# A change to a kernel

A Trainium2 kernel in raw Bass. Each change is traced through the code before it is run; then its result is given, and at the end why.

## The inputs

From the reference program:

~~~python
D_MODEL = 1024
BATCH = 1
SEQ = 512
DEPTH = 2
DEC_BATCH = 8
DEC_SEQ = 8
PAST_LEN = 4096
PAGE_SIZE = 128
D_MIX = D_MODEL
D_HALF = D_MIX // 2
LRU_HEADS = 8
LRU_HEAD_DIM = D_HALF // LRU_HEADS
LRU_CONV = 4
RG_C = 8.0
SC_CONV = 3
FFN_CONV = 3
D_FF = 2816
N_IN = 5 * D_HALF
EPS = 1e-6
kernel_name = "hybrid_rglru_shortconv_convffn_step"
_drawn_inputs = setup_inputs
def setup_inputs(seed: int = 0) -> dict:
    key = jax.random.key(seed)
    ks = iter(jax.random.split(key, 40))
    nrm = lambda shape, s: jax.random.normal(next(ks), shape, jnp.float32) * s
    d = {}
    d["x_prompt"] = nrm((BATCH, SEQ, D_MODEL), 1.0)
    d["x_sample"] = nrm((DEC_BATCH, DEC_SEQ, D_MODEL), 1.0)
    d["c_prompt"] = nrm((BATCH, D_MODEL), 1.0)
    d["c_sample"] = nrm((DEC_BATCH, D_MODEL), 1.0)
    d["state_lru_h"] = nrm((DEPTH, DEC_BATCH, D_HALF), 0.5)
    d["state_lru_conv"] = nrm((DEPTH, DEC_BATCH, LRU_CONV - 1, D_HALF), 0.5)
    d["state_sc_conv"] = nrm((DEPTH, DEC_BATCH, SC_CONV - 1, D_HALF), 0.5)
    d["state_ffn_conv"] = nrm((DEPTH, DEC_BATCH, FFN_CONV - 1, D_FF), 0.5)
    d["w_ada"] = nrm((DEPTH, D_MODEL, 6 * D_MODEL), 0.5 * D_MODEL ** -0.5)
    d["b_ada"] = nrm((DEPTH, 6 * D_MODEL), 0.01)
    d["norm1_g"] = 1.0 + nrm((DEPTH, D_MODEL), 0.01)
    d["norm2_g"] = 1.0 + nrm((DEPTH, D_MODEL), 0.01)
    d["w_in"] = nrm((DEPTH, D_MODEL, N_IN), D_MODEL ** -0.5)
    d["lru_conv_w"] = nrm((DEPTH, LRU_CONV, D_HALF), LRU_CONV ** -0.5)
    d["lru_conv_b"] = nrm((DEPTH, D_HALF), 0.01)
    d["lru_wa"] = nrm((DEPTH, LRU_HEADS, LRU_HEAD_DIM, LRU_HEAD_DIM), LRU_HEAD_DIM ** -0.5)
    d["lru_ba"] = nrm((DEPTH, D_HALF), 0.01)
    d["lru_wx"] = nrm((DEPTH, LRU_HEADS, LRU_HEAD_DIM, LRU_HEAD_DIM), LRU_HEAD_DIM ** -0.5)
    d["lru_bx"] = nrm((DEPTH, D_HALF), 0.01)
    u = jax.random.uniform(next(ks), (DEPTH, D_HALF), jnp.float32, 0.9, 0.999)
    a0 = u ** (1.0 / RG_C)
    d["lru_lambda"] = jnp.log(a0) - jnp.log1p(-a0)
    d["sc_conv_w"] = nrm((DEPTH, SC_CONV, D_HALF), SC_CONV ** -0.5)
    d["w_out"] = nrm((DEPTH, D_MIX, D_MODEL), D_MIX ** -0.5)
    d["ffn_w_up"] = nrm((DEPTH, D_MODEL, 2 * D_FF), D_MODEL ** -0.5)
    d["ffn_conv_w"] = nrm((DEPTH, FFN_CONV, D_FF), FFN_CONV ** -0.5)
    d["ffn_w_down"] = nrm((DEPTH, D_FF, D_MODEL), D_FF ** -0.5)
    d["final_g"] = 1.0 + nrm((D_MODEL,), 0.01)
    return d
def setup_inputs(seed=0):
    import zlib
    import numpy as np
    out = dict(_drawn_inputs(seed))
    spreads = {}
    factors = {'norm1_g': 3.772,
     'norm2_g': 26.719,
     'lru_ba': 43.319,
     'lru_bx': 30.467,
     'final_g': 31.062,
     'lru_conv_b': 4.554}
    for name, (base, spread) in spreads.items():
        noise = np.random.default_rng([zlib.crc32(name.encode()), seed]).standard_normal(out[name].shape)
        drawn = base * np.exp(spread * noise) if base else spread * noise
        out[name] = __import__('jax').numpy.asarray(drawn.astype(out[name].dtype))
    for name, factor in factors.items():
        out[name] = (out[name] * factor).astype(out[name].dtype)
    return out
~~~

## The kernel

This version passes the check below. Parts that the changes do not touch are left out, as marked.

~~~python
from contextlib import ExitStack
import concourse.bass as bass
from concourse import mybir
F32 = mybir.dt.float32
F32R = mybir.dt.float32r
ALU = mybir.AluOpType
ACT = mybir.ActivationFunctionType
P = 128
EPS = 1e-6
RG_C = 8.0
def hybrid_trunk_kernel(nc, a, o):
    L, D = a["w_ada"].shape[:2]
    SEQ = a["x_prompt"].shape[1]
    NB, TS = a["x_sample"].shape[:2]
    DH = a["lru_lambda"].shape[1]
    DFF = a["ffn_conv_w"].shape[2]
    HD = a["lru_wa"].shape[2]
    KX, KH, KF = D // P, DH // P, DFF // P
    HALF = (SEQ + NB * TS) // 2
    HP, HB = SEQ // 2, NB // 2
    HS = HALF - HP
    TOK = 2 * HALF
    PADS = 3
    SB0, SW = PADS + SEQ, PADS + TS
    PADW = SB0 + NB * SW
    NJ = 1 + NB
# ... lines 27 to 30 left out
    V_FW, V_SH, V_SLC, V_SSC, V_SF, V_SP, V_NSP, VN = 108, 174, 206, 302, 366, 718, 722, 726
    VT = [(0, 108, 4, 0), (1, 98, 4, 108), (2, 96, 4, 206), (3, 64, 4, 302),
          (4, 128, 5, 0), (5, 128, 5, 128), (6, 96, 5, 256)]
    N_LCS, N_SCS, N_HS, N_LCP, N_SCP, N_HP, N_FP, N_FS, NN = 0, 96, 160, 192, 204, 212, 216, 260, 612
    NST = [(0, 96), (96, 96), (192, 68), (260, 128), (388, 128), (516, 96)]
# ... lines 36 to 40 left out
    T_UP, T_DN = [28, 52, 76], [44, 68, 88]
    TL, PL = 96, 48
    MOD_SH1, MOD_G1, MOD_SH2, MOD_SC2, MOD_G2 = 0, 16, 24, 32, 40
    MOD_SC1 = 8
    with ExitStack() as ctx:
        def sb(name, shape, dt=F32):
            return ctx.enter_context(nc.sbuf_tensor(name, shape, dt))
        def sem(name):
            return ctx.enter_context(nc.semaphore(name))
        X = sb("X", [P, KX, 2, HALF])
        NH = sb("norm_hi", [P, KX, 2, HALF], F32R)
        NL = sb("norm_lo", [P, KX, 2, HALF], F32R)
        MH = sb("mid_hi", [P, 8, 2, HALF], F32R)
        ML = sb("mid_lo", [P, 8, 2, HALF], F32R)
        RAW = sb("w_raw", [P, 2, 8, 256])
        WH = sb("w_hi", [P, 2, 8, 256], F32R)
        WL = sb("w_lo", [P, 2, 8, 256], F32R)
        AW = sb("ada_w", [P, 2048])
        CT = sb("silu_c", [P, KX, 32])
        VEC = sb("vec", [P, L, VN])
        CUR = sb("vec_now", [P, VN])
        MOD = sb("mod", [P, 6 * KX, NJ])
        GS = sb("gain", [P, KX, NJ])
        BNEXT = sb("bias_next", [P, 16])
        ADS = sb("ada_rows", [P, 512])
        BLK = sb("gate_w", [P, 2, KH, P])
        IDN = sb("ident", [P, P])
        ONE = sb("ones", [P, P])
        AVG = sb("avg", [P, 1])
        EPST = sb("eps", [P, 1])
        STD = sb("std", [P, 6])
        RST = sb("rstd", [P, 6])
        FG = sb("final_gain", [P, KX])
        NS = sb("new_states", [P, NN])
        SMALL = sb("small", [P, 160])
        XTMP = sb("x_tmp", [P, 2, NST_])
        WORK = sb("work", [P, 15 * PADW])
        def wk(i):
            return WORK[:, i * PADW:(i + 1) * PADW]
        CIN = [wk(0), wk(1)]
        XC = [wk(2 + c) for c in range(KH)]
        Z = [wk(6 + c) for c in range(KH)]
        TR, TI, TT = wk(10), wk(11), wk(12)
        HID = [wk(13), wk(14)]
# ... lines 85 to 95 stand in the diff
        B_R, B_I, B_MISC, B_ADA = 4, 5, 6, 7
        def halves(t):
            return t[:, 0:TOK].rearrange("p (h n) -> p h n", h=2)
        def pr(t3):
            return t3[:, :, 0:HP]
        def sm(t3):
            return t3[:, :, HP:HALF].rearrange("p h (b t) -> p h b t", t=TS)
        def pp(t):
            return t[:, PADS:SB0].rearrange("p (h n) -> p h n", h=2)
        def spad(t):
            return t[:, SB0:PADW].rearrange("p (b n) -> p b n", b=NB)
        def sp4(t):
            return t[:, SB0:PADW].rearrange("p (h b n) -> p h b n", h=2, b=HB)[:, :, :, PADS:SW]
        def slot(s):
            return PS[:, 2 * s:2 * s + 2, 0:HALF]
        def perseq(v):
            return v.rearrange("p (h b u) -> p h b u", h=2, u=1).broadcast_to([P, 2, HB, TS])
        def token_tiles():
            return [(i, i // 2, (i % 2) * P, P) if i < 4 else (i, i - 4, HP, HS) for i in range(6)]
        tile_done = sem("tile_done")
        psum_free = [sem("psum_free0"), sem("psum_free1")]
        raw_full = [sem("raw_full0"), sem("raw_full1")]
        hi_done, lo_done = sem("hi_done"), sem("lo_done")
        ada_w_full, ada_slices = sem("ada_w_full"), sem("ada_slices")
        ada_rows_ready, ada_cols_done, mod_ready = sem("ada_rows_ready"), sem("ada_cols_done"), sem("mod_ready")
        blk_full, gate_done, gate_read, xc_ready = sem("blk_full"), sem("gate_done"), sem("gate_read"), sem("xc_ready")
        lru_act, m2_ready, scan_ready = sem("lru_act"), sem("m2_ready"), sem("scan_ready")
        conv_out, gelu_out = sem("conv_out"), sem("gelu_out")
        lru_prod, prod_hi, mid_ready = sem("lru_prod"), sem("prod_hi"), sem("mid_ready")
        norm_f, norm_hi, norm_ready = sem("norm_f"), sem("norm_hi_ready"), sem("norm_ready")
        x_ready, sq_ready, acc_ready = sem("x_ready"), sem("sq_ready"), sem("acc_ready")
        stat_done, std_ready, diag_ready, rs_done = sem("stat_done"), sem("std_ready"), sem("diag_ready"), sem("rs_done")
        ns_ready, ns_rows, ns_out = sem("ns_ready"), sem("ns_rows"), sem("ns_out")
        dve_step, act_step, pool_step = sem("dve_step"), sem("act_step"), sem("pool_step")
        c_in, v_in, x_in, ident_ready = sem("c_in"), sem("v_in"), sem("x_in"), sem("ident_ready")
        c_cols, c_sig, c_ready, v_cols, v_ready = sem("c_cols"), sem("c_sig"), sem("c_ready"), sem("v_cols"), sem("v_ready")
# ... lines 132 to 137 stand in the diff
            return l * TL + t + 5
        def read(l, t):
            return l * (TL // 2) + t // 2 + 2
        @block.sync
        def _(sp):
            for r, src in ((0, a["c_prompt"]), (8, a["c_sample"])):
                src = src.rearrange("b (k p) -> (b k) p", p=P)
                sp.dma_start(VROW[r:r + src.shape[0], 14, :], src).then_inc(c_in, 16)
            sp.dma_start(VROW[72:80, 14, :], a["final_g"].rearrange("(k p) -> k p", p=P)).then_inc(c_in, 16)
            sp.dma_start(XROW[:, 0:4, :], a["x_prompt"][0].rearrange("(a p) n -> p a n", p=P)).then_inc(x_in, 16)
# ... lines 148 to 153 stand in the diff
                sp.dma_start(RAW[:, s, 0:src.shape[1], :], src).then_inc(raw_full[s], 16)
            with sp.Fori(0, L) as l:
# ... lines 156 to 181 left out
        def _(pool):
# ... lines 183 to 190 left out
            def ada_load(n, l, r, k):
                chunk = l * KX + k
                pool.wait_ge(ada_slices, n + 1)
# ... lines 194 to 201 stand in the diff
                for m, w in enumerate(("lru_wa", "lru_wx")):
                    for q in range(2):
                        src = a[w][bass.ds(l, 1)].rearrange("o (c q) i j -> q i (o c) j", q=2)[q]
                        pool.dma_start(BLK[q * HD:(q + 1) * HD, m, :, q * HD:(q + 1) * HD], src).then_inc(blk_full, 16)
# ... lines 206 to 210 left out
        def _(pe):
            T = nc.tensor
# ... lines 213 to 237 stand in the diff
                pe.wait_ge(ada_rows_ready, m)
                for q in range(4):
                    last = T.transpose(PS[:, B_MISC, q * P:(q + 1) * P], ADS[:, q * P:(q + 1) * P], IDN[:])
                last.then_inc(ada_cols_done, 1)
            def norm_stats(m):
                pe.wait_ge(acc_ready, m)
                for i, h, t0, w in token_tiles():
                    last = T.matmul(PS[0:w, B_ADA, i:i + 1], ACC[:, h * HALF + t0:h * HALF + t0 + w], AVG[:],
                                    start=True, stop=True)
                last.then_inc(stat_done, 1)
# ... lines 248 to 265 stand in the diff
                    pe.wait_ge(x_ready, k - 1)
# ... lines 267 to 300 stand in the diff
                            T.matmul(PS[:, B_MISC, m * NST_:(m + 1) * NST_], BLK[:, m, c, :],
# ... lines 302 to 315 stand in the diff
                        for i, (c0, n) in enumerate(NST):
# ... lines 317 to 332 stand in the diff
                    last = T.transpose(PS[0:w, 2 * s + k // 4, (k % 4) * P:(k % 4 + 1) * P], X[:, k, h, t0:t0 + w], IDN[:])
                last.then_inc(y_cols, 1)
        @block.scalar
        def _(act):
# ... lines 337 to 354 left out
            def split(l, n, q=0):
                s = n % 2
                act.wait_ge(raw_full[s], l * (8 * PL) + q * 16 + 16 * (n // 2 + 1))
                act.wait_ge(tile_done, l * TL + q * 4 + (2 * n + 2))
                A(WH[:, s], RAW[:, s], ACT.Copy).then_inc(hi_done, 1)
            def ada_rows(m, first=False):
                act.wait_ge(ada_slices, m * 8 + 1)
                if not first:
                    act.wait_ge(ada_cols_done, m - 1)
                A(ADS[:], PS[:, B_ADA, :], ACT.Copy).then_inc(ada_rows_ready, 1)
            def std(m):
# ... lines 366 to 380 stand in the diff
                A(VEC[:, l, 366:718], PS[:, 5, 0:352], ACT.Copy).then_inc(v_ready, 1)
            act.wait_ge(v_ready, 2 * L)
            for l in range(L):
# ... lines 384 to 403 stand in the diff
                act.wait_ge(ns_out, l * (16 * len(NSO)) + 16)
                for c in range(KH):
                    act.wait_ge(tile_done, done(l, T_CS + c))
                    A(pp(Z[c]), pr(slot(c % 2)), ACT.Copy)
# ... lines 408 to 414 stand in the diff
                        act.wait_ge(scan_ready, l * 4 + c)
                    act.wait_ge(gate_done, l * 8 + (2 * c + 3))
                    for m, (row, b, v) in enumerate(((TR, B_R, V_BA), (TI, B_I, V_BX))):
                        bias = CUR[:, v + c:v + c + 1]
# ... lines 419 to 425 left out
                    A(TT[:, PADS:], TT[:, PADS:], ACT.Sqrt).then_inc(lru_act, 1)
                def sc_round(c):
                    act.wait_ge(psum_free[c % 2], read(l, T_BS + c))
# ... lines 429 to 434 stand in the diff
                sc_round(1)
                split(l, 8)
# ... lines 437 to 441 left out
                for c in range(KH):
# ... lines 443 to 445 left out
                    A(CIN[c % 2][:, PADS:PADS + TOK].rearrange("p (h n) -> p h n", h=2), slot(c % 2),
                      ACT.Gelu_apprx_tanh).then_inc(psum_free[c % 2], 1)
                    if c == 1:
                        split(l, 10)
                    act.wait_ge(lru_prod, l * 4 + (c + 1))
# ... lines 451 to 456 stand in the diff
                    square(l * 16 + 8, m)
# ... lines 458 to 464 stand in the diff
                    with act.Fori(0, K // 2) as q:
                        split(l, T_UP[g] // 2 + 1, q)
# ... lines 467 to 478 left out
                    nd = T_DN[g] // 2
                    split(l, nd + 1)
                    if g < 2:
# ... lines 482 to 508 stand in the diff
        def _(dve):
            V = nc.vector
# ... lines 511 to 520 left out
            def split(l, n, q=0):
                s = n % 2
                dve.wait_ge(hi_done, l * PL + q * 2 + (n + 1))
                V.tensor_tensor(WL[:, s], RAW[:, s], WH[:, s].bitcast(F32), ALU.subtract).then_inc(lo_done, 1)
            def low(dst_lo, src, hi, signal):
                V.tensor_tensor(dst_lo, src, hi.bitcast(F32), ALU.subtract).then_inc(signal, 1)
            def product(row, g2, g4, src, signal):
                V.tensor_tensor(pr(halves(row)), g2, pr(src), ALU.mult)
                V.tensor_tensor(sm(halves(row)), g4, sm(src), ALU.mult).then_inc(signal, 1)
            def modulation(m, c0, bias):
                dve.wait_ge(ada_cols_done, m)
                out = MOD[:, c0:c0 + 16, :].rearrange("p (g q) j -> p g q j", g=4)
# ... lines 533 to 549 stand in the diff
                    ins.then_inc(acc_ready, 1)
            def rstd(m):
                dve.wait_ge(std_ready, m)
                step(V.reciprocal(RST[:], STD[:]))
                V.tensor_tensor(DIAG, IDN[:].rearrange("p (u n) -> p u n", u=1).broadcast_to([P, 6, P]),
# ... lines 555 to 573 stand in the diff
                                       op0=ALU.mult, op1=ALU.add)
                tmp = XTMP[:, s].rearrange("p (h b t) -> p h b t", h=2, t=TS)
                V.tensor_tensor(tmp, sm(slot(s)), perseq(mod(1, NJ)), ALU.mult).then_inc(psum_free[s], 1)
# ... lines 577 to 582 left out
            def conv3(out, row, w):
                step(V.tensor_scalar(out[:, PADS:], row[:, PADS:], w(2), None, ALU.mult))
                for k in range(2):
                    ins = V.scalar_tensor_tensor(out=out[:, PADS:], in0=row[:, k + 1:PADW - 2 + k], scalar=w(k),
                                                 in1=out[:, PADS:], op0=ALU.mult, op1=ALU.add)
                    if k == 0:
                        step(ins)
                return ins
# ... lines 591 to 596 left out
            V.tensor_copy(FG[:], PS[:, B_MISC, 72:80]).then_inc(c_ready, 1)
            for k in range(KX):
# ... lines 599 to 611 stand in the diff
            step(V.tensor_tensor(Zs, E, Q, ALU.mult))
            step(V.tensor_tensor(Z2, Zs, Zs, ALU.mult))
# ... lines 614 to 617 left out
            for l in range(L):
                m0, q0 = M0[:, 4 * l:4 * l + 4], Q[:, 4 * l:4 * l + 4]
                step(V.tensor_scalar(m0, VEC[:, l, V_LAM:V_LAM + 4], -1.0, 0.0, ALU.mult, ALU.max))
                step(V.scalar_tensor_tensor(out=m0, in0=q0, scalar=2.0, in1=m0, op0=ALU.mult, op1=ALU.add))
# ... lines 622 to 635 stand in the diff
                nlcs = NS[:, N_LCS:N_LCS + 96].rearrange("p (b k c) -> p b k c", k=3, c=KH)
# ... lines 637 to 691 left out
                def short_conv(c):
                    s = c % 2
                    step(conv3(CIN[0], Z[c], lambda k: CUR[:, V_SW + 4 * k + c:V_SW + 4 * k + c + 1]))
                    dve.wait_ge(tile_done, done(l, T_BS + c))
                    product(HID[s], pp(CIN[0]), sp4(CIN[0]), slot(s), psum_free[s])
# ... lines 697 to 703 stand in the diff
                lru_scan(0)
                split(l, 6)
                c_times_h(3)
                lru_m2(1)
# ... lines 708 to 718 stand in the diff
                lru_scan(3)
# ... lines 720 to 729 left out
                for m in range(KX):
                    residual(done(l, T_WOUT + m), m % 2, X[:, m], lambda a_, b_, m=m: MOD[:, MOD_G1 + m, a_:b_],
# ... lines 732 to 737 stand in the diff
                    if m in (1, 3, 5):
                        split(l, 12 + m // 2)
# ... lines 740 to 776 stand in the diff
                        with dve.Fori(0, 2) as q:
# ... lines 778 to 786 left out
                            assert step.n == 4
# ... lines 788 to 793 stand in the diff
                                     read(l, T_DN[g] + m), x_ready)
                            if m:
                                sum_square(l * 16 + 16, m - 1)
# ... lines 797 to 817 stand in the diff
        "state_ffn_conv", "w_ada", "b_ada", "norm1_g", "norm2_g", "w_in", "lru_conv_w", "lru_conv_b", "lru_wa",
        "lru_ba", "lru_wx", "lru_bx", "lru_lambda", "sc_conv_w", "w_out", "ffn_w_up", "ffn_conv_w", "ffn_w_down",
        "final_g"]
def kernel(**inputs):
# ... lines 822 to 829 left out
    L, DB, _, DH = inputs["state_lru_conv"].shape
    DFF = inputs["state_ffn_conv"].shape[3]
# ... lines 832 to 839 left out
~~~

## The check

Each version is built for the chip and then run in the instruction-level simulator with its race detector on. The run must end, and the outputs must be finite and agree with the reference within bounds. A version can fail by a data race, a semaphore race, a deadlock, NaN or inf, wrong values, a read of memory that it has not written, or a refusal by the build. The simulator fills memory that was never written with NaN and refuses most reads of bytes that still belong to an earlier tile. The race detector takes semaphore waits and drains, with what follows from them, as order. Queue order serves between TensorE's matmuls and transposes, except in the row-tile case below; on another engine it does not order a compute instruction's write after an earlier compute instruction's read, whatever the distance. It also counts as data races, when nothing orders them, two engines on one PSUM bank and 32-partition quadrant, reads included; two matmuls from different row tiles of one tiling mode into one bank and quadrant; and two Pool instructions in which different Q7 cores both read or both write the same 16 partitions, the cores being counted from each operand's start partition. A wait on an engine's compute instruction covers its earlier compute instructions. Most reads of SBUF or PSUM bytes last written under another tensor's name are refused, padding included.

## Change 1, to the kernel above

~~~diff
--- before.py
+++ after.py
@@ -85,11 +85,16 @@
         UC, GE = [wk(2), wk(3)], [wk(4), wk(5)]
         ACC = wk(14)[:, 0:TOK]
         SQ = [wk(11)[:, 0:TOK], wk(12)[:, 0:TOK]]
-        T1 = wk(5)[:, 0:TOK]
+        SQ0 = [NS[:, 0:TOK], CUR[:, 0:TOK]]
+        RSS = wk(4)[:, 0:TOK]
+        T1 = [wk(3)[:, 0:TOK], wk(5)[:, 0:TOK]]
         DIAG = WORK[:, 13 * PADW:13 * PADW + 6 * P].rearrange("p (i n) -> p i n", i=6)
         NSR = WORK[:, 7 * PADW:7 * PADW + 6 * P].rearrange("p (i n) -> p i n", i=6)
         XROW = WORK[:, 0:6 * D].rearrange("p (a n) -> p a n", a=6)
         VROW = WORK[:, 6 * D:6 * D + 15 * P].rearrange("p (a n) -> p a n", a=15)
+        RAWF = [RAW[:, i].rearrange("p k n -> p (k n)") for i in range(2)]
+        EARLY = [(AW[:], None), (RAWF[0], None), (RAWF[1], None), (WORK[:, 0:2048], None), (WORK[:, 2048:4096], None),
+                 (WORK[:, 4096:6144], None), (AW[:], 0), (WORK[:, 0:2048], 3)]
         YROW = [RAW[:, i // 2].rearrange("p k n -> p (k n)")[:, (i % 2) * D:(i % 2 + 1) * D] for i in range(4)] \
             + [AW[:, 0:D], AW[:, D:2 * D]]
         PS = ctx.enter_context(nc.psum_tensor("ps", [P, 8, 512], F32))
@@ -132,6 +137,8 @@
         x_cols, lam_e = sem("x_cols"), sem("lam_e")
         y_gain, y_cols, y_out = sem("y_gain"), sem("y_cols"), sem("y_out")
         y_rows = [sem("y_rows_act"), sem("y_rows_dve")]
+        early_full = [sem(f"early_full{k}") for k in range(KX)]
+        t1_ready, rs_copied, ns_read = sem("t1_ready"), sem("rs_copied"), sem("ns_read")
         NVEC = 16 * L
         block = ctx.enter_context(nc.Block())
         def done(l, t):
@@ -148,6 +155,14 @@
             xs = a["x_sample"].rearrange("b t n -> (b t) n")
             for h in range(2):
                 sp.dma_start(XROW[0:HS, 4 + h, :], xs[h * HS:(h + 1) * HS, :]).then_inc(x_in, 16)
+            ada0 = a["w_ada"][0].rearrange("(k p) c -> k p c", p=P)
+            for k, (dst, after) in enumerate(EARLY):
+                if k == 3:
+                    sp.wait_ge(x_cols, KX)
+                if after is not None:
+                    sp.wait_ge(ada_slices, after + 2)
+                sp.dma_start(dst, ada0[k, :, 0:2048]).then_inc(early_full[k], 16)
+            sp.wait_ge(ada_slices, 4)
             def load(p, s, src):
                 src = src.rearrange("o (k p) c -> p (o k) c", p=P)
                 sp.wait_ge(lo_done, p + 1)
@@ -194,8 +209,6 @@
                 pool.dma_start(AW[:], a["w_ada"].rearrange("l (k p) c -> (l k) p c", p=P)
                                [bass.ds(chunk, 1), :, r * 2048:(r + 1) * 2048]
                                .rearrange("o p c -> p (o c)")).then_inc(ada_w_full, 16)
-            with pool.Fori(0, KX) as k:
-                ada_load(k, 0, 0, k)
             pool.wait_ge(pool_step, 2)
             with pool.Fori(0, L) as l:
                 pool.wait_ge(gate_done, l * 8 + 1)
@@ -213,25 +226,45 @@
             pe.sem_inc(tile_done, 4)
             pe.sem_inc(ada_slices, 1)
             pe.sem_inc(gate_done, 1)
+            def chunk(i, s, k, xh, xl, start, stop):
+                r, c = i // 2, (i % 2) * P
+                for h in range(2):
+                    out = PS[:, 2 * s + h, 0:HALF]
+                    T.matmul(out, WH[:, r, k, c:c + P], xh[:, k, h, :], start=start, stop=False)
+                    T.matmul(out, WH[:, r, k, c:c + P], xl[:, k, h, :], start=False, stop=False)
+                    last = T.matmul(out, WL[:, r, k, c:c + P], xh[:, k, h, :], start=False, stop=stop)
+                return last
             def tile(pair, i, xh, xl, order, ready=None):
-                s, r, c = i % 2, i // 2, (i % 2) * P
                 if i % 2 == 0:
-                    pe.wait_ge(lo_done, pair + (r + 3))
-                pe.wait_ge(psum_free[s], pair + (r + 1))
+                    pe.wait_ge(lo_done, pair + (i // 2 + 3))
+                pe.wait_ge(psum_free[i % 2], pair + (i // 2 + 1))
                 for j, k in enumerate(order):
                     if ready is not None:
                         pe.wait_ge(ready[0], ready[1] + (j + 1))
-                    for h in range(2):
-                        out = PS[:, 2 * s + h, 0:HALF]
-                        T.matmul(out, WH[:, r, k, c:c + P], xh[:, k, h, :], start=(j == 0), stop=False)
-                        T.matmul(out, WH[:, r, k, c:c + P], xl[:, k, h, :], start=False, stop=False)
-                        last = T.matmul(out, WL[:, r, k, c:c + P], xh[:, k, h, :], start=False,
-                                        stop=(j == len(order) - 1))
+                    last = chunk(i, i % 2, k, xh, xl, j == 0, j == len(order) - 1)
                 last.then_inc(tile_done, 1)
+            def first_quad(pair, ready, rs):
+                for k in range(KX):
+                    pe.wait_ge(norm_ready, ready + (k + 1))
+                    for i in range(4):
+                        if k == 0:
+                            if i % 2 == 0:
+                                pe.wait_ge(lo_done, pair + (i // 2 + 3))
+                            if i < 2:
+                                pe.wait_ge(psum_free[i], pair + 1)
+                            if i == 3:
+                                pe.wait_ge(rs_copied, rs)
+                        last = chunk(i, i, k, NH, NL, k == 0, k == KX - 1)
+                        if k == KX - 1:
+                            last.then_inc(tile_done, 1)
             def ada_slice(n, k):
-                pe.wait_ge(ada_w_full, n * 16 + 16)
+                src = EARLY[k][0] if n is None else AW
+                if n is None:
+                    pe.wait_ge(early_full[k], 16)
+                else:
+                    pe.wait_ge(ada_w_full, (n - KX) * 16 + 16)
                 for g in range(4):
-                    last = T.matmul(PS[32 * g:32 * g + 32, B_ADA, :], CT[:, k, :], AW[:, g * 512:(g + 1) * 512],
+                    last = T.matmul(PS[32 * g:32 * g + 32, B_ADA, :], CT[:, k, :], src[:, g * 512:(g + 1) * 512],
                                     start=(k == 0), stop=(k == KX - 1))
                 last.then_inc(ada_slices, 1)
             def ada_turn(m):
@@ -248,18 +281,11 @@
             def norm_spread(m):
                 pe.wait_ge(diag_ready, m)
                 for i, h, t0, w in token_tiles():
-                    last = T.matmul(PS[:, 4 + h, t0:t0 + w], ONE[0:w, :], DIAG[0:w, i, 0:w], start=True, stop=True)
+                    last = T.matmul(PS[:, 6 + h, t0:t0 + w], ONE[0:w, :], DIAG[0:w, i, 0:w], start=True, stop=True)
                 last.then_inc(rs_done, 1)
             pe.wait_ge(ident_ready, 4)
             pe.wait_ge(c_in, 48)
             T.transpose(PS[:, B_MISC, 0:80], VROW[0:80, 14, :], IDN[0:80, 0:80]).then_inc(c_cols, 1)
-            pe.wait_ge(v_in, 16 * NVEC)
-            for l in range(L):
-                if l:
-                    pe.wait_ge(v_ready, 2 * l)
-                for i, n, b, c in VT:
-                    last = T.transpose(PS[:, b, c:c + n], VROW[0:n, 7 * l + i, :], IDN[0:n, 0:n])
-                last.then_inc(v_cols, 1)
             pe.wait_ge(x_in, 48)
             for k in range(KX):
                 if k >= 2:
@@ -267,34 +293,48 @@
                 for i, h, t0, w in token_tiles():
                     last = T.transpose(PS[:, 2 * (k % 2) + h, t0:t0 + w], XROW[0:w, i, k * P:(k + 1) * P], IDN[0:w, 0:w])
                 last.then_inc(x_cols, 1)
+            norm_stats(1)
             pe.wait_ge(c_ready, 1)
+            pe.wait_ge(std_ready, 1)
             for k in range(KX):
-                ada_slice(k, k)
+                ada_slice(None, k)
+                if k == 3:
+                    pe.wait_ge(v_in, 16 * NVEC)
+                    for l in range(L):
+                        if l:
+                            pe.wait_ge(v_ready, 2 * l)
+                        for i, n, b, c in VT:
+                            last = T.transpose(PS[:, b, c:c + n], VROW[0:n, 7 * l + i, :], IDN[0:n, 0:n])
+                        last.then_inc(v_cols, 1)
             ada_turn(1)
+            pe.wait_ge(mod_ready, 1)
+            norm_spread(1)
             with pe.Fori(0, L) as l:
-                pe.wait_ge(ada_rows_ready, l * 3 + 1)
-                norm_stats(l * 2 + 1)
-                norm_spread(l * 2 + 1)
-                for t in range(T_UP[0]):
+                first_quad(l * PL, l * 16, l * 2 + 1)
+                for t in range(4, T_UP[0]):
                     if t < T_WOUT:
-                        tile(l * PL + t // 4 * 2, t % 4, NH, NL, range(KX), (norm_ready, l * 16) if t == 0 else None)
+                        tile(l * PL + t // 4 * 2, t % 4, NH, NL, range(KX))
                     else:
                         tile(l * PL + t // 4 * 2, t % 4, MH, ML, [4, 5, 6, 7, 0, 1, 2, 3],
                              (mid_ready, l * 30) if t == T_WOUT else None)
-                    if t in (8, 20):
-                        ada_turn(l * 3 + (2 if t == 8 else 3))
-                    if not 8 <= t < 12:
-                        i, k = (0, t) if t < 8 else (1, t - 12) if t < 20 else (2, t - 20)
-                        if k == 0:
-                            pe.wait_ge(ada_rows_ready, l * 3 + (i + 1))
-                        ada_slice(l * 24 + (8 + 8 * i + k), k)
+                    if t in (12, 20):
+                        if t == 12:
+                            pe.wait_ge(gate_read, l * 8 + 4)
+                        ada_turn(l * 3 + (2 if t == 12 else 3))
+                    i, k = (t - 4) // 8, (t - 4) % 8
+                    if t == 4:
+                        pe.wait_ge(psum_free[1], l * PL + 3)
+                    if k == 0:
+                        pe.wait_ge(ada_rows_ready, l * 3 + (i + 1))
+                    ada_slice(l * 24 + (8 + 8 * i + k), k)
                     if t in (9, 11, 13, 15):
                         c = (t - 9) // 2
                         pe.wait_ge(xc_ready, l * 4 + (c + 1))
                         if c == 0:
                             pe.wait_ge(blk_full, l * 64 + 64)
-                            pe.wait_ge(mod_ready, l * 3 + 2)
                         else:
+                            if c == 2:
+                                pe.wait_ge(mod_ready, l * 3 + 2)
                             pe.wait_ge(gate_read, l * 8 + 2 * c)
                         for m, b in ((0, B_R), (1, B_I)):
                             T.matmul(PS[:, b, :], BLK[:, m, c, :], XC[c][:, PADS:SB0], start=True, stop=True)
@@ -302,14 +342,20 @@
                                      spad(XC[c])[:, :, PADS:SW], start=True, stop=True).then_inc(gate_done, 1)
                 pe.wait_ge(ada_rows_ready, l * 3 + 4)
                 norm_stats(l * 2 + 2)
-                ada_turn(l * 3 + 4)
+                pe.wait_ge(mod_ready, l * 3 + 3)
                 norm_spread(l * 2 + 2)
+                first_quad(l * PL + T_UP[0] // 2, l * 16 + 8, l * 2 + 2)
                 made = 8
                 for g, K in enumerate(GROUPS):
-                    with pe.Fori(0, K // 2) as q:
+                    with pe.Fori(1 if g == 0 else 0, K // 2) as q:
                         for i in range(4):
-                            tile(l * PL + q * 2 + T_UP[g] // 2, i, NH, NL, range(KX),
-                                 (norm_ready, l * 16 + 8) if g == 0 and i == 0 else None)
+                            tile(l * PL + q * 2 + T_UP[g] // 2, i, NH, NL, range(KX))
+                    if g == 0:
+                        ada_turn(l * 3 + 4)
+                    with pe.Fori(0, 2 if g < 2 else 1) as q:
+                        for i in range(4):
+                            tile(l * PL + q * 2 + T_DN[g] // 2, i, MH, ML, range(K),
+                                 (mid_ready, l * 30 + made) if i == 0 else None)
                     if g == 2:
                         pe.wait_ge(ns_ready, l + 1)
                         pe.wait_ge(mod_ready, l * 3 + 4)
@@ -317,16 +363,16 @@
                             last = T.transpose(PS[0:n, B_MISC if i < 4 else B_R, (i % 4) * P:(i % 4 + 1) * P],
                                                NS[:, c0:c0 + n], IDN[:])
                         last.then_inc(ns_rows, 1)
-                    with pe.Fori(0, 2) as q:
                         for i in range(4):
-                            tile(l * PL + q * 2 + T_DN[g] // 2, i, MH, ML, range(K),
-                                 (mid_ready, l * 30 + made) if i == 0 else None)
+                            tile(l * PL + T_DN[g] // 2 + 2, i, MH, ML, range(K))
                     made += K
-            norm_stats(2 * L + 1)
+                norm_stats(l * 2 + 3)
+                pe.wait_ge(ns_read, l * 6 + 6)
+                norm_spread(l * 2 + 3)
             for i, h, t0, w in token_tiles():
-                s = i % 2
-                if i >= 2:
-                    pe.wait_ge(y_rows[s], i // 2)
+                s = i % 3
+                if i >= 3:
+                    pe.wait_ge(y_rows[(i - 3) % 2], (i - 3) // 2 + 1)
                 for k in range(KX):
                     if i == 0:
                         pe.wait_ge(y_gain, k + 1)
@@ -366,15 +412,22 @@
                 act.wait_ge(stat_done, m)
                 A(STD[:, 0:4], PS[:, B_ADA, 0:4], ACT.Sqrt, bias=EPST[:])
                 A(STD[0:HS, 4:6], PS[0:HS, B_ADA, 4:6], ACT.Sqrt, bias=EPST[0:HS, :]).then_inc(std_ready, 1)
-            def norm_round(n):
+            def square(n, m, sq=SQ):
+                act.wait_ge(x_ready, n + (m + 1))
+                A(halves(sq[m % 2]), X[:, m], ACT.Square).then_inc(sq_ready, 1)
+            def norm_round(m, n, sh):
+                act.wait_ge(t1_ready, n + 1)
+                A(halves(RSS), PS[:, 6:8, 0:HALF], ACT.Copy).then_inc(rs_copied, 1)
                 for k in range(KX):
+                    act.wait_ge(t1_ready, n + (k + 1))
+                    A(pr(NH[:, k]), pr(halves(T1[k % 2])), ACT.Identity, scale=GS[:, k, 0:1], bias=MOD[:, sh + k, 0:1])
                     act.wait_ge(norm_f, n + (k + 1))
-                    A(NH[:, k], halves(HID[k % 2]), ACT.Copy).then_inc(norm_hi, 1)
-            def square(n, m):
-                act.wait_ge(x_ready, n + (m + 1))
-                A(halves(SQ[m % 2]), X[:, m], ACT.Square).then_inc(sq_ready, 1)
+                    A(NH[:, k, :, HP:HALF], halves(HID[k % 2])[:, :, HP:HALF], ACT.Copy).then_inc(norm_hi, 1)
             act.wait_ge(c_cols, 1)
             A(SMALL[:, 0:72], PS[:, B_MISC, 0:72], ACT.Sigmoid).then_inc(c_sig, 1)
+            for k in range(KX):
+                square(0, k, SQ0)
+            std(1)
             for l in range(L):
                 act.wait_ge(v_cols, l + 1)
                 A(VEC[:, l, 0:366], PS[:, 4, 0:366], ACT.Copy).then_inc(v_ready, 1)
@@ -384,20 +437,17 @@
                 A(SMALL[:, 80 + 4 * l:84 + 4 * l], VEC[:, l, V_LAM:V_LAM + 4], ACT.Abs).then_inc(act_step, 1)
             act.wait_ge(act_step, L)
             A(SMALL[:, 88:96], SMALL[:, 80:88], ACT.Exp, scale=-1.0).then_inc(lam_e, 1)
-            for k in range(KX):
-                square(0, k)
             ada_rows(1, first=True)
             with act.Fori(0, L) as l:
                 split(l, 0)
-                std(l * 2 + 1)
-                norm_round(l * 16)
+                norm_round(l * 2 + 1, l * 16, MOD_SH1)
                 split(l, 1)
                 for c in range(KH):
                     act.wait_ge(tile_done, done(l, c))
                     if c >= 2:
                         act.wait_ge(xc_ready, l * 4 + (c - 1))
-                    A(pp(CIN[c % 2]), pr(slot(c % 2)), ACT.Copy)
-                    A(sp4(CIN[c % 2]), sm(slot(c % 2)), ACT.Copy).then_inc(psum_free[c % 2], 1)
+                    A(pp(CIN[c % 2]), pr(slot(c)), ACT.Copy)
+                    A(sp4(CIN[c % 2]), sm(slot(c)), ACT.Copy).then_inc(psum_free[c % 2], 1)
                     if c == 1:
                         split(l, 2)
                 split(l, 3)
@@ -408,7 +458,6 @@
                     A(sp4(Z[c]), sm(slot(c % 2)), ACT.Copy).then_inc(psum_free[c % 2], 1)
                     if c == 1:
                         split(l, 4)
-                ada_rows(l * 3 + 2)
                 split(l, 5)
                 def gates(c):
                     if c:
@@ -429,6 +478,7 @@
                     A(MH[:, 4 + c], halves(HID[c % 2]), ACT.Copy).then_inc(prod_hi, 1)
                 gates(0)
                 split(l, 6)
+                ada_rows(l * 3 + 2)
                 gates(1)
                 split(l, 7)
                 sc_round(0)
@@ -451,6 +501,7 @@
                     A(MH[:, c], halves(HID[c % 2]), ACT.Copy).then_inc(prod_hi, 1)
                 ada_rows(l * 3 + 3)
                 split(l, 11)
+                act.preload_act_table(ACT.Sqrt)
                 for m in range(KX):
                     if m == 7:
                         ada_rows(l * 3 + 4)
@@ -458,7 +509,7 @@
                     if m in (1, 3, 5):
                         split(l, 12 + m // 2)
                 std(l * 2 + 2)
-                norm_round(l * 16 + 8)
+                norm_round(l * 2 + 2, l * 16 + 8, MOD_SH2)
                 made = 0
                 for g, K in enumerate(GROUPS):
                     act.preload_act_table(ACT.Gelu_apprx_tanh)
@@ -482,27 +533,30 @@
                         for n in range(nd + 2, nd + 5):
                             split(l, n)
                     else:
-                        act.wait_ge(ns_rows, l + 1)
-                        for i, (c0, n) in enumerate(NST):
-                            A(NSR[0:n, i, :], PS[0:n, B_MISC if i < 4 else B_R, (i % 4) * P:(i % 4 + 1) * P], ACT.Copy)\
-                                .then_inc(act_step, 1)
-                        act.wait_ge(act_step, l * 6 + (L + 6))
+                        act.preload_act_table(ACT.Sqrt)
+                        for m in range(KX):
+                            square(l * 16 + 16, m)
+                            if m in (1, 3):
+                                split(l, nd + 2 + m // 2)
+                            if m == 4:
+                                act.wait_ge(ns_rows, l + 1)
+                                for i, (c0, n) in enumerate(NST):
+                                    A(NSR[0:n, i, :], PS[0:n, B_MISC if i < 4 else B_R, (i % 4) * P:(i % 4 + 1) * P],
+                                      ACT.Copy).then_inc(ns_read, 1)
+                        std(l * 2 + 3)
+                        act.wait_ge(ns_read, l * 6 + 6)
                         for name, i, r, n, r0 in NSO:
                             dst = o["new_" + name][bass.ds(l, 1)]
                             dst = dst.rearrange("o b (c p) -> (o b c) p", p=P) if len(dst.shape) == 3 else \
                                 dst.rearrange("o b k (c p) -> (o b k c) p", p=P)
                             act.dma_start(dst[r0:r0 + n], NSR[r:r + n, i, :]).then_inc(ns_out, 16)
-                        for m in range(KX):
-                            square(l * 16 + 16, m)
-                            if m in (1, 3):
-                                split(l, nd + 2 + m // 2)
                     made += K
-            std(2 * L + 1)
             for i, h, t0, w in token_tiles():
+                s = i % 3
                 if i % 2 == 0:
                     act.wait_ge(y_cols, i + 1)
                     act.wait_ge(diag_ready, 2 * L + 1)
-                    A(YROW[i][0:w].rearrange("p (b n) -> p b n", b=2), PS[0:w, 0:2, :], ACT.Copy,
+                    A(YROW[i][0:w].rearrange("p (b n) -> p b n", b=2), PS[0:w, 2 * s:2 * s + 2, :], ACT.Copy,
                       scale=RST[0:w, i:i + 1]).then_inc(y_rows[0], 1)
             act.wait_ge(ns_out, 16 * L * len(NSO) + 16)
         @block.vector
@@ -533,17 +587,16 @@
                 src = PS[:, B_MISC, :].rearrange("p (q g j) -> p g q j", q=4, g=4)[:, :, :, 0:NJ]
                 b = bias.rearrange("p (g q u) -> p g q u", g=4, u=1).broadcast_to([P, 4, 4, NJ])
                 V.tensor_tensor(out, src, b, ALU.add).then_inc(mod_ready, 1)
-                dve.wait_ge(mod_ready, m)
             def gains(c0, v):
                 step(V.tensor_scalar(GS[:], MOD[:, c0:c0 + KX, :], 1.0, None, ALU.add))
                 g = CUR[:, v:v + KX].rearrange("p (k u) -> p k u", u=1).broadcast_to([P, KX, NJ])
                 step(V.tensor_tensor(GS[:], GS[:], g, ALU.mult))
-            def sum_square(n, m):
+            def sum_square(n, m, sq=SQ):
                 dve.wait_ge(sq_ready, n + (m + 1))
                 if m == 0:
-                    ins = V.tensor_copy(ACC, SQ[0])
+                    ins = V.tensor_copy(ACC, sq[0])
                 else:
-                    ins = V.tensor_tensor(ACC, ACC, SQ[m % 2], ALU.add)
+                    ins = V.tensor_tensor(ACC, ACC, sq[m % 2], ALU.add)
                 if m < KX - 1:
                     step(ins)
                 else:
@@ -555,19 +608,24 @@
                                 RST[:].rearrange("p (i u) -> p i u", u=1).broadcast_to([P, 6, P]),
                                 ALU.mult).then_inc(diag_ready, 1)
             def normalise(m, n, sh):
-                def lows(k):
+                def scaled(k):
+                    rs = PS[:, 6:8, 0:HALF] if k == 0 else halves(RSS)
+                    V.tensor_tensor(halves(T1[k % 2]), X[:, k], rs, ALU.mult).then_inc(t1_ready, 1)
+                    dve.wait_ge(t1_ready, n + (k + 1))
+                dve.wait_ge(rs_done, m)
+                scaled(0)
+                for k in range(KX):
+                    f, t = halves(HID[k % 2]), halves(T1[k % 2])
+                    V.tensor_tensor(sm(f), sm(t), perseq(GS[:, k, 1:NJ]), ALU.mult)
+                    step(V.tensor_scalar(pr(f), pr(t), GS[:, k, 0:1], MOD[:, sh + k, 0:1], ALU.mult, ALU.add))
+                    V.tensor_tensor(sm(f), sm(f), perseq(MOD[:, sh + k, 1:NJ]), ALU.add).then_inc(norm_f, 1)
+                    if 0 < k < KX - 1:
+                        scaled(k + 1)
                     dve.wait_ge(norm_hi, n + (k + 1))
                     low(NL[:, k], halves(HID[k % 2]), NH[:, k], norm_ready)
-                dve.wait_ge(rs_done, m)
-                for k in range(KX):
-                    f = halves(HID[k % 2])
-                    step(V.tensor_tensor(halves(T1), X[:, k], PS[:, 4:6, 0:HALF], ALU.mult))
-                    V.tensor_scalar(pr(f), pr(halves(T1)), GS[:, k, 0:1], MOD[:, sh + k, 0:1], ALU.mult, ALU.add)
-                    step(V.tensor_tensor(sm(f), sm(halves(T1)), perseq(GS[:, k, 1:NJ]), ALU.mult))
-                    V.tensor_tensor(sm(f), sm(f), perseq(MOD[:, sh + k, 1:NJ]), ALU.add).then_inc(norm_f, 1)
-                    if k:
-                        lows(k - 1)
-                lows(KX - 1)
+                    if k == 0:
+                        dve.wait_ge(rs_copied, m)
+                        scaled(1)
             def residual(wait, s, xm, mod, free, signal=None):
                 dve.wait_ge(tile_done, wait)
                 V.scalar_tensor_tensor(out=pr(xm), in0=pr(slot(s)), scalar=mod(0, 1), in1=pr(xm),
@@ -599,13 +657,10 @@
                 dve.wait_ge(x_cols, k + 1)
                 V.tensor_copy(X[:, k], slot(k % 2)).then_inc(x_ready, 1)
                 if k:
-                    sum_square(0, k - 1)
-            sum_square(0, KX - 1)
-            for row in CIN + [TR, TI]:
-                step(V.memset(row[:, 0:PADS], 0.0))
-            for row in Z + [TR, TI]:
-                step(V.memset(spad(row)[:, :, 0:PADS], 0.0))
+                    sum_square(0, k - 1, SQ0)
+            sum_square(0, KX - 1, SQ0)
             dve.wait_ge(lam_e, 1)
+            rstd(1)
             E, Zs, Z2, Q, M0 = (SMALL[:, c:c + 8] for c in (88, 96, 104, 112, 120))
             step(V.tensor_scalar(Q, E, 2.0, None, ALU.add))
             step(V.reciprocal(Q, Q))
@@ -622,14 +677,19 @@
                 step(V.tensor_scalar(VEC[:, l, V_SP:V_SP + 4], m0, RG_C, None, ALU.mult))
                 step(V.tensor_scalar(VEC[:, l, V_NSP:V_NSP + 4], m0, -RG_C, None, ALU.mult))
             modulation(1, MOD_SH1, VEC[:, 0, 0:16])
+            dve.wait_ge(ada_slices, KX + 1)
+            for row in CIN + [TR, TI]:
+                step(V.memset(row[:, 0:PADS], 0.0))
+            for row in Z + [TR, TI]:
+                step(V.memset(spad(row)[:, :, 0:PADS], 0.0))
             before = step.n
             with dve.Fori(0, L) as l:
                 step.base, step.n = l * DVE_STEPS + before, 0
                 after = l * -1 + (L - 1)
                 step(V.tensor_copy(CUR[:], VEC[:, bass.ds(l, 1), :].rearrange("p o n -> p (o n)")))
+                dve.wait_ge(mod_ready, l * 3 + 1)
                 gains(MOD_SC1, V_N1)
                 split(l, 0)
-                rstd(l * 2 + 1)
                 normalise(l * 2 + 1, l * 16, MOD_SH1)
                 split(l, 1)
                 slc = CUR[:, V_SLC:V_SLC + 96].rearrange("p (b k c) -> p b k c", k=3, c=KH)
@@ -697,7 +757,6 @@
                     dve.wait_ge(prod_hi, l * 30 + (c + 1))
                     low(ML[:, 4 + c], halves(HID[s]), MH[:, 4 + c], mid_ready)
                 c_times_h(0)
-                modulation(l * 3 + 2, 16, CUR[:, 16:32])
                 c_times_h(1)
                 lru_m2(0)
                 c_times_h(2)
@@ -708,11 +767,12 @@
                 lru_scan(1)
                 split(l, 7)
                 short_conv(0)
+                modulation(l * 3 + 2, 16, CUR[:, 16:32])
                 short_conv(1)
                 split(l, 8)
                 lru_m2(2)
+                short_conv(2)
                 lru_scan(2)
-                short_conv(2)
                 short_conv(3)
                 split(l, 9)
                 lru_m2(3)
@@ -732,6 +792,7 @@
                              read(l, T_WOUT + m), x_ready)
                     if m == 0:
                         modulation(l * 3 + 3, 32, CUR[:, 32:48])
+                        dve.wait_ge(mod_ready, l * 3 + 3)
                         gains(MOD_SC2, V_N2)
                     else:
                         sum_square(l * 16 + 8, m - 1)
@@ -740,37 +801,44 @@
                 sum_square(l * 16 + 8, KX - 1)
                 step(V.tensor_copy(BNEXT[:], VEC[:, bass.ds(after, 1), 0:16].rearrange("p o n -> p (o n)")))
                 rstd(l * 2 + 2)
-                modulation(l * 3 + 4, MOD_SH1, BNEXT[:])
                 normalise(l * 2 + 2, l * 16 + 8, MOD_SH2)
                 ssf = CUR[:, V_SF:V_SF + 352].rearrange("p (b k m) -> p b k m", k=2, m=KF)
                 nfs = NS[:, N_FS:N_FS + 352].rearrange("p (b k m) -> p b k m", k=2, m=KF)
                 nfp = NS[:, N_FP:N_FP + 44].rearrange("p (k m) -> p k m", m=KF)
+                def up_quad(g, q, made, v_slot):
+                    split(l, T_UP[g] // 2 + 1, q)
+                    for e in range(2):
+                        row = CIN[e]
+                        ch = bass.ds(q * 2 + (made + e), 1)
+                        step(V.tensor_copy(spad(row)[:, :, 1:3], ssf[:, :, :, ch].rearrange("p b k o -> p b (k o)")))
+                        dve.wait_ge(psum_free[e], l * PL + q * 2 + (T_UP[g] // 2 + 2))
+                        V.tensor_copy(nfp[:, :, ch].rearrange("p k o -> p (k o)"), row[:, SB0 - 2:SB0])
+                        V.tensor_copy(nfs[:, :, :, ch].rearrange("p b k o -> p b (k o)"), spad(row)[:, :, SW - 2:SW])
+                        conv3(UC[e], row, lambda k: CUR[:, bass.ds(q * 2 + (V_FW + KF * k + made + e), 1)])\
+                            .then_inc(conv_out, 1)
+                    split(l, T_UP[g] // 2 + 2, q)
+                    for e in range(2):
+                        dve.wait_ge(tile_done, l * TL + q * 4 + (T_UP[g] + 2 + e + 5))
+                        dve.wait_ge(gelu_out, l * KF + q * 2 + (made + e + 1))
+                        product(HID[e], pp(GE[e]), sp4(GE[e]), slot(v_slot + e), psum_free[e])
+                        dve.wait_ge(prod_hi, l * 30 + q * 2 + (8 + made + e + 1))
+                        mid = bass.ds(q * 2 + e, 1)
+                        low(ML[:, mid].rearrange("p o h n -> p (o h) n"), halves(HID[e]),
+                            MH[:, mid].rearrange("p o h n -> p (o h) n"), mid_ready)
                 made = 0
                 for g, K in enumerate(GROUPS):
-                    base, at = step.base, step.n
-                    with dve.Fori(0, K // 2) as q:
+                    base, at, first = step.base, step.n, 0
+                    if g == 0:
+                        up_quad(0, 0, 0, 2)
+                        first = 1
+                        assert step.n == at + UP_STEPS
+                    with dve.Fori(first, K // 2) as q:
                         step.base, step.n = base + at + q * UP_STEPS, 0
-                        split(l, T_UP[g] // 2 + 1, q)
-                        for e in range(2):
-                            row = CIN[e]
-                            ch = bass.ds(q * 2 + (made + e), 1)
-                            step(V.tensor_copy(spad(row)[:, :, 1:3], ssf[:, :, :, ch].rearrange("p b k o -> p b (k o)")))
-                            dve.wait_ge(psum_free[e], l * PL + q * 2 + (T_UP[g] // 2 + 2))
-                            V.tensor_copy(nfp[:, :, ch].rearrange("p k o -> p (k o)"), row[:, SB0 - 2:SB0])
-                            V.tensor_copy(nfs[:, :, :, ch].rearrange("p b k o -> p b (k o)"), spad(row)[:, :, SW - 2:SW])
-                            conv3(UC[e], row, lambda k: CUR[:, bass.ds(q * 2 + (V_FW + KF * k + made + e), 1)])\
-                                .then_inc(conv_out, 1)
-                        split(l, T_UP[g] // 2 + 2, q)
-                        for e in range(2):
-                            dve.wait_ge(tile_done, l * TL + q * 4 + (T_UP[g] + 2 + e + 5))
-                            dve.wait_ge(gelu_out, l * KF + q * 2 + (made + e + 1))
-                            product(HID[e], pp(GE[e]), sp4(GE[e]), slot(e), psum_free[e])
-                            dve.wait_ge(prod_hi, l * 30 + q * 2 + (8 + made + e + 1))
-                            mid = bass.ds(q * 2 + e, 1)
-                            low(ML[:, mid].rearrange("p o h n -> p (o h) n"), halves(HID[e]),
-                                MH[:, mid].rearrange("p o h n -> p (o h) n"), mid_ready)
+                        up_quad(g, q, made, 0)
                         assert step.n == UP_STEPS, step.n
                     step.base, step.n = base, at + UP_STEPS * (K // 2)
+                    if g == 0:
+                        modulation(l * 3 + 4, MOD_SH1, BNEXT[:])
                     nd = T_DN[g] // 2
                     if g < 2:
                         base, at = step.base, step.n
@@ -788,6 +856,7 @@
                         step.base, step.n = base, at + 8
                     else:
                         V.tensor_copy(XTMP[:, 0, 0:1], NS[:, 0:1]).then_inc(ns_ready, 1)
+                        dve.wait_ge(ns_ready, l + 1)
                         split(l, nd + 1)
                         for m in range(KX):
                             residual(done(l, T_DN[g] + m), m % 2, X[:, m], lambda a_, b_, m=m: MOD[:, MOD_G2 + m, a_:b_],
@@ -797,21 +866,20 @@
                             if m in (1, 3):
                                 split(l, nd + 2 + m // 2)
                         sum_square(l * 16 + 16, KX - 1)
+                        rstd(l * 2 + 3)
                     made += K
                 assert step.n == DVE_STEPS, step.n
             step.base, step.n = L * DVE_STEPS + before, 0
             for k in range(KX):
                 V.tensor_scalar(X[:, k], X[:, k], FG[:, k:k + 1], None, ALU.mult).then_inc(y_gain, 1)
-            dve.wait_ge(std_ready, 2 * L + 1)
-            V.reciprocal(RST[:], STD[:]).then_inc(diag_ready, 1)
-            dve.wait_ge(diag_ready, 2 * L + 1)
             for i, h, t0, w in token_tiles():
+                s = i % 3
                 if i % 2:
                     dve.wait_ge(y_cols, i + 1)
-                    V.tensor_scalar(YROW[i][0:w].rearrange("p (b n) -> p b n", b=2), PS[0:w, 2:4, :],
+                    V.tensor_scalar(YROW[i][0:w].rearrange("p (b n) -> p b n", b=2), PS[0:w, 2 * s:2 * s + 2, :],
                                     RST[0:w, i:i + 1], None, ALU.mult).then_inc(y_rows[1], 1)
 UP_STEPS = 6
-DVE_STEPS = 196
+DVE_STEPS = 180
 _OUT = ["y_prompt", "y_sample", "new_lru_h_p", "new_lru_conv_p", "new_sc_conv_p", "new_ffn_conv_p",
         "new_lru_h_s", "new_lru_conv_s", "new_sc_conv_s", "new_ffn_conv_s"]
 _INS = ["x_prompt", "x_sample", "c_prompt", "c_sample", "state_lru_h", "state_lru_conv", "state_sc_conv",
~~~

### Trace

1. The hunks, in order.
- Buffers: `SQ0` (`NS`, `CUR`), `RSS` = `wk(4)`, two `T1` rows, `EARLY` (`AW`, `RAW`, `WORK[0:6144]`).
- New semaphores `early_full`, `t1_ready`, `rs_copied`, `ns_read`.
- SP: eight early `w_ada` loads; Pool loses its first loop.
- PE: `first_quad` on banks 0–7; `ada_slice` sources; `norm_spread` moves to banks 6–7; prologue reordered; `ada_turn` and slices shifted; `NST` transposes moved; final `s = i % 3`.
- ACT: `norm_round` rewritten, `slot(c)`, `ada_rows` moved, `NSR` copies at `m == 4`.
- DVE: wait leaves `modulation`, `normalise` rewritten, memsets moved, `up_quad`, `rstd` moved, `DVE_STEPS = 180`.

2. Sizes. HALF = 288, TOK = 576, PADW = 515 + 88 = 603, `WORK` = 9045 columns. `XROW` is 0–6143, `VROW` 6144–8063, `ACC` 8442–9017, `DIAG` 7839–8606. `NS` (612) and `CUR` (726) hold 576 columns. No tensor is added.

3. `DVE_STEPS`. `normalise` drops from two `step` calls per k to one: 8 × 2 calls = 16, and 196 − 16 = 180. The count agrees.

4. Early loads. k = 3..5 overwrite `XROW` after `sp.wait_ge(x_cols, KX)`. k = 6 waits `ada_slices` ≥ 2 (preset 1 plus slice 0, the `AW` reader); k = 7 waits ≥ 5 (slice 3). `ada_slices` ≥ 4 frees both `RAW` halves. Pool's first load, n = 8, waits ≥ 9; PE waits `(n - KX) * 16 + 16` = 16. The Pool caller is left out. The memsets into `WORK` now follow `ada_slices` ≥ 9.

5. Prologue. Can `rstd(1)` write `DIAG` over live data? It follows `lam_e`, hence `v_ready` ≥ 4, so the `VROW` rows from 7839 were transposed, row 14 earlier; `std_ready` covers PE's read of `ACC`. Slices start in bank 7 after `std_ready` ≥ 1. `norm_spread(1)` waits `mod_ready` ≥ 1 for bank 6, and `ada_turn(1)` waited `ada_rows_ready` for bank 7. Is there a cycle? `lam_e` needs slice 3 and the `VT` transposes, neither of which needs `rstd(1)`. `CUR` is rewritten after stepped reads and `acc_ready`, which `std_ready` covers.

6. Banks 6–7 in `normalise`. DVE reads them in `scaled(0)` and raises `t1_ready` to n + 1; ACT copies to `RSS` after that; tile 3 of `first_quad` waits `rs_copied`. The three engines are in sequence. Tile 2 (banks 4–5) in layer 1 follows `ns_read` ≥ 6.

7. `T1` and `HID` reuse. `scaled(k + 1)` overwrites `T1[(k+1) % 2]`: ACT's read at k − 1 is covered by `norm_hi` n + k, DVE's by the `step`. Does anything cover `low(k)` reading `HID[k % 2]` before trip k + 2 writes it? The order is `low(k)`, mult, `step`, add, `scaled(k + 2)` with its wait, so yes. The `step` waits on the `tensor_scalar`, covering the earlier `sm(f)` mult before the add. ACT's direct write of `pr(NH)` precedes the copy that raises `norm_hi`. Whether Identity accepts pointer scale and bias into `F32R` the Trainium skill does not say beyond allowing both pointers.

8. `HID[0]` = `wk(13)` and `HID[1]`/`ACC` alias `DIAG`; `rs_done` orders PE's read first. `DIAG` also overlaps `ACC`, read by `norm_stats` before `std_ready`.

9. Main loop, l = 0. `psum_free` presets are left out; `done(l,t) = t + 5`, `read(l,t) = t//2 + 2` imply a preset of 1. At t = 4, `psum_free[1]` ≥ 3 means ACT's copy c = 3 (banks 6–7) is done, so slice 0 may write bank 7. Tile 4 waits `psum_free[0]` ≥ 3, after c = 2, covering c = 0.

10. Bank 6 between gates and turns. Gate c = 0 (t = 9) writes it after t = 4's wait; c = 1 (t = 11) waits `gate_read` ≥ 2; `ada_turn(2)` at t = 12 waits `gate_read` ≥ 4; c = 2 waits `mod_ready` ≥ 2. Does `ada_turn(3)` at t = 20 follow ACT's c = 3 reads? It waits `ada_rows_ready` ≥ 3, raised after the gates in ACT's stream if `gates(3)` is in the omitted lines; c = 3's write follows `gate_read` ≥ 6.

11. Cycle test for the late `modulation(2)`. It needs `ada_turn(2)` after tile 12; `short_conv(0)` before it needs tile `T_BS`, whose value is left out. With `T_BS` = 12, tile 12 needs `lo_done` ≥ 9 (split 6) and `psum_free[0]` ≥ 7. Tile 13 needs no DVE work past `c_times_h(3)`. Gate c = 2 also needs `xc_ready` ≥ 3, whose producer is left out. `short_conv(2)` needs tile 14: split 7 and `psum_free[0]` ≥ 8 from `short_conv(0)`. ACT's `gates(1)` precedes `split(7)` and of PE's work needs only up to t = 11. No cycle shows.

12. `ada_rows(3)`: slices at t = 12..19 start after `ada_rows_ready` ≥ 2. Slices t = 20..27 follow ≥ 3. `norm_stats(2)` waits ≥ 4. `ada_rows(4)` overwrites `ADS` after `ada_cols_done` ≥ 3; `ada_turn(4)` reads it later. Does `ada_turn(4)` write bank 6 behind DVE's read of `slot(3)`? Tile q = 1, i = 3 waits `psum_free[1]` ≥ 14 + 2 + 2 = 18. Gelu raises 16, the q = 0 product 17, so it is covered. Tile q = 1, i = 1 waits 17, later than needed but reachable.

13. `modulation(4)` overwrites `MOD[0:16]` after ACT's `norm_round`, covered by `norm_hi`. Its old wait is replaced by `mod_ready` ≥ l·3 + 1 before `gains`. `MOD[16:32]` readers are covered by the waits at l·3 + 3 (`MOD_SH2`) and, for `MOD_G1` at m = 0, by later steps.

14. `RSS` = `XC[2]` = `GE[0]`, `T1` = `UC[1]`, `GE[1]`: all within `WORK`, one name. ACT's `RSS` write follows `t1_ready`; Gelu writes to `GE` follow `conv_out`, after `normalise`.

15. State output. `NSR` is `WORK` 4221–4988 (`wk(7)`, `wk(8)`), apart from `SQ`, `DIAG`, `T1`, `RSS`. PE transposes after tiles 88–91; ACT copies after `square(4)`, which needs residual 4, tile 92. Tile 92 needs `lo_done` for pair 46: (44 + 2) + 3 = 49, split nd + 2 = 46 at m = 1. Tile 94 needs 50, split 47 at m = 3. Both precede. The transposes need `ns_ready`, raised before DVE's splits. ACT's bank 6 read and `norm_stats` on bank 7 do not share a bank; `norm_spread` waits `ns_read`.

16. Tail. The last `norm_spread(5)` writes banks 6–7 unread. Transposes use banks 0–5; i = 2 uses 4–5, after `ns_read` ≥ 12. i = 3 waits `y_rows[0]` ≥ 1, i = 4 `y_rows[1]` ≥ 1, i = 5 `y_rows[0]` ≥ 2: the readers of tiles 0, 1, 2. Is DVE's in-place scaling of `X` ordered after ACT's squares? `sq_ready` covers them. Banks 0–3 were read by residuals, covered through `acc_ready`. DVE's `RST` read follows the `step` in `rstd`. `YROW` on `RAW` follows split 47's `lo_done`, through later waits.

17. Weighing. No printed access lacks an order. The riskiest is the sharing of banks 6–7 between DVE, ACT and tile 3 of `first_quad`, closed by `act.wait_ge(t1_ready, n + 1)` and `pe.wait_ge(rs_copied, rs)`. Residual doubt lies in omitted Pool, gate and `SP` lines, where a race would be the likeliest fault. The version is expected to pass.

Verdict before the run: it passes the check (chance of passing: 62 in 100).

### Result

The version passed the check.

## Why change 1 passed

A near version failed with a data race:

~~~text
RaceCondition: Single-core race (core 0)
WRITE(x_tmp) without proper synchronization with prior op WRITE(x_tmp) which is DVE instruction #598, but this WRITE is only synchronized with DVE instructions through #597.
Prior Instruction I-7090 : DVE TensorCopy out=[dt.float32@x_tmp_set:[[128, 128], [1, 1]]] in=[dt.float32@new_states_set:[[612, 128], [1, 1]]]  update:S[ns_ready]++1
Current Instruction I-7099 : DVE TensorTensor out=[dt.float32@x_tmp_set:[[128, 128], [1, 64]]] in=[dt.float32@ps_set+256:[[4096, 128], [512, 2], [1, 32]], dt.float32@mod_set+361:[[432, 128], [1, 8], [0, 8]]] op=AluOpType.mult  update:S[psum_free0]++1
~~~

From that version to this one:

~~~diff
--- before.py
+++ after.py
@@ -857,4 +857,5 @@
                     else:
                         V.tensor_copy(XTMP[:, 0, 0:1], NS[:, 0:1]).then_inc(ns_ready, 1)
+                        dve.wait_ge(ns_ready, l + 1)
                         split(l, nd + 1)
                         for m in range(KX):
~~~

The tightest spot was `XTMP[:, 0]` in the last down-projection group. DVE writes one column with `V.tensor_copy(XTMP[:, 0, 0:1], NS[:, 0:1]).then_inc(ns_ready, 1)` (I-7090). `residual` at m = 0 then rewrites the slot with `V.tensor_tensor(tmp, sm(slot(s)), ...)`. That is I-7099: it updates `psum_free0` and reads `mod_set+361` = 40 × 9 + 1, the `MOD_G2` row.

The kernel before the change has both writes and no DVE wait on `ns_ready` between them. There PE ran `pe.wait_ge(ns_ready, l + 1)` before tile `T_DN[2]` = 88, so the `tile_done` wait in `residual` carried the order.

The change moves that PE wait behind tiles 88–91, so tile 88 no longer implies the copy finished. In the near version the write was synchronised only through DVE #597, and the copy is #598. The added `dve.wait_ge(ns_ready, l + 1)` waits on the copy itself and restores the order.

The deciding rule comes from the message: DVE queue order did not order these two writes, and a semaphore wait does. The Trainium skill, "VectorE: DVE Perf Modes", measures stale reads after a same-engine write, not write after write. The effect on a chip is not run.

The trace in hindsight. One clause is false. Step 12 says "Gelu raises 16", but in `up_quad` DVE waits for `psum_free[e]` ≥ 16 before it reads `CIN[e]` and runs `conv3`, and Gelu follows `conv_out` (step 14). The 16 therefore comes from an earlier reader of the slot, whose line is not printed. The step's counts and conclusion stand. Steps 6, 7, 10 and 16 closed the new bank 6–7, `T1` and tail orderings, and these carried the forecast.

The trace missed the pair that the near version exposes. Step 1 omits the hunk adding `dve.wait_ge(ns_ready, l + 1)`. Step 15 treats `ns_ready` only as PE's gate. Step 17's "No printed access lacks an order" holds, but `XTMP` was not tested.

Several steps rested on left-out lines: 4 (Pool caller), 9 (presets), 10 (`gates(3)`), 11 (`T_BS` = 12 guessed) and 12 (the incrementer of 16). The pass shows that no fault lay there or in step 7's Identity write into `F32R`, for the build and the simulator only; it does not confirm the guessed values.

To carry over. When a change moves one engine's wait later in its stream, list the accesses on other engines that were ordered only through that wait, including dummy writes that exist to carry a `then_inc`. For each, find the wait that now orders it against the next write to the same bytes.
